# A change to a kernel

A Trainium2 kernel in raw Bass. Each change is traced through the code before it is run; then its result is given, and at the end why.

## The inputs

From the reference program:

~~~python
D_MODEL = 1024
BATCH = 1
SEQ = 1024
DEPTH = 2
DEC_BATCH = 1
DEC_SEQ = 32
PAST_LEN = 2048
CHUNK = 64
A_HEADS = 4
A_HEAD_DIM = 64
A_WIDTH = A_HEADS * A_HEAD_DIM
A_CHUNK = 128
B_HEADS = 8
B_KV_HEADS = 2
HEAD_DIM = 64
B_WIDTH = B_HEADS * HEAD_DIM
B_KV_WIDTH = B_KV_HEADS * HEAD_DIM
IDX_HEADS = 4
IDX_DIM = 64
TOPK_MAX = 256
Q_BLOCK = 128
ROPE_THETA = 10000.0
C_GROUPS = 4
C_WIDTH = 256
CONV_WIDTH = 31
MIX_WIDTH = A_WIDTH + B_WIDTH + C_WIDTH
D_FF = -(-(8 * D_MODEL) // (3 * 256)) * 256
N_MOD = 6
EPS = 1e-6
IN_SIZES = (2 * A_WIDTH, B_WIDTH, B_KV_WIDTH, B_KV_WIDTH, IDX_HEADS * IDX_DIM, IDX_DIM, IDX_HEADS, 2 * C_WIDTH)
N_IN = 2 * A_WIDTH + B_WIDTH + 2 * B_KV_WIDTH + IDX_HEADS * IDX_DIM + IDX_DIM + IDX_HEADS + 2 * C_WIDTH
kernel_name = 'hybrid_streaming_encoder_step'
_drawn_inputs = setup_inputs
def setup_inputs(seed: int = 0) -> dict:
    key = jax.random.key(seed)
    kk = jax.random.split(key, 26)
    nrm = lambda k, shape, s: jax.random.normal(k, shape, jnp.float32) * s
    return {
        'x_prompt': nrm(kk[0], (BATCH, SEQ, D_MODEL), 1.0),
        'x_sample': nrm(kk[1], (DEC_BATCH, DEC_SEQ, D_MODEL), 1.0),
        'cache_k': nrm(kk[2], (DEPTH, DEC_BATCH, PAST_LEN, B_KV_HEADS, HEAD_DIM), 1.0),
        'cache_v': nrm(kk[3], (DEPTH, DEC_BATCH, PAST_LEN, B_KV_HEADS, HEAD_DIM), 1.0),
        'cache_kidx': nrm(kk[4], (DEPTH, DEC_BATCH, PAST_LEN, IDX_DIM), 1.0),
        'state_conv': nrm(kk[5], (DEPTH, DEC_BATCH, CONV_WIDTH - 1, C_WIDTH), 0.5),
        'c_prompt': nrm(kk[6], (BATCH, D_MODEL), 1.0),
        'c_sample': nrm(kk[7], (DEC_BATCH, D_MODEL), 1.0),
        'w_ada': nrm(kk[8], (DEPTH, D_MODEL, N_MOD * D_MODEL), 0.5 * D_MODEL ** -0.5),
        'b_ada': nrm(kk[9], (DEPTH, N_MOD * D_MODEL), 0.01),
        'g_norm1': 1.0 + nrm(kk[10], (DEPTH, D_MODEL), 0.01),
        'g_norm2': 1.0 + nrm(kk[11], (DEPTH, D_MODEL), 0.01),
        'w_in': nrm(kk[12], (DEPTH, D_MODEL, N_IN), D_MODEL ** -0.5),
        'w_spatial': nrm(kk[13], (DEPTH, A_HEADS, A_CHUNK, A_CHUNK), A_CHUNK ** -0.5),
        'b_spatial': 1.0 + nrm(kk[14], (DEPTH, A_HEADS, A_CHUNK), 0.1),
        'w_dw': nrm(kk[15], (DEPTH, CONV_WIDTH, C_WIDTH), CONV_WIDTH ** -0.5),
        'b_dw': nrm(kk[16], (DEPTH, C_WIDTH), 0.01),
        'g_cnorm': 1.0 + nrm(kk[17], (DEPTH, C_WIDTH), 0.01),
        'w_out': nrm(kk[18], (DEPTH, MIX_WIDTH, D_MODEL), MIX_WIDTH ** -0.5),
        'w_gate': nrm(kk[19], (DEPTH, D_MODEL, D_FF), D_MODEL ** -0.5),
        'w_up': nrm(kk[20], (DEPTH, D_MODEL, D_FF), D_MODEL ** -0.5),
        'w_down': nrm(kk[21], (DEPTH, D_FF, D_MODEL), D_FF ** -0.5),
        'g_final': 1.0 + nrm(kk[22], (D_MODEL,), 0.01),
    }
def setup_inputs(seed=0):
    import zlib
    import numpy as np
    out = dict(_drawn_inputs(seed))
    spreads = {}
    factors = {'b_ada': 3.325,
     'g_norm1': 4.915,
     'g_norm2': 8.0,
     'b_spatial': 3.802,
     'b_dw': 8.0,
     'g_cnorm': 8.0,
     'g_final': 5.646}
    for name, (base, spread) in spreads.items():
        noise = np.random.default_rng([zlib.crc32(name.encode()), seed]).standard_normal(out[name].shape)
        drawn = base * np.exp(spread * noise) if base else spread * noise
        out[name] = __import__('jax').numpy.asarray(drawn.astype(out[name].dtype))
    for name, factor in factors.items():
        out[name] = (out[name] * factor).astype(out[name].dtype)
    return out
~~~

## The kernel

This version passes the check below. Parts that the changes do not touch are left out, as marked.

~~~python
from contextlib import ExitStack
import numpy as np
import concourse.bass as bass
from concourse import mybir
ALU = mybir.AluOpType
ACT = mybir.ActivationFunctionType
AX = mybir.AxisListType
F32 = mybir.dt.float32
F32R = mybir.dt.float32r
BF16 = mybir.dt.bfloat16
U32 = mybir.dt.uint32
P = 128
D = 1024
KD = D // P
SEQ, DEC, PAST = 1024, 32, 2048
TOK = SEQ + DEC
NT, TW = 3, TOK // 3
DEPTH = 2
# ... lines 19 to 49 left out
ORDER = [u for i in range(-1, QB) for u in
         [("L", n) for n, x in enumerate(L_UNITS) if x[0] == i + 1] + [("S", n) for n, x in enumerate(S_UNITS) if x[0] == i]]
PAIRS = (0, 4, 6)
PLACE = {u: PAIRS[at % 3] for at, u in enumerate(ORDER)}
IN_PLACE_BEFORE = {u: ORDER[at - 3] for at, u in enumerate(ORDER) if at >= 3}
# ... lines 55 to 71 left out
LN_EXP = "natural_log_exp_and_others"
# ... lines 73 to 77 left out
TILE = TOK * 4
ADA_PE, ADA_DVE = 3, 1
ADA_FIRST = 4 * (ADA_PE + ADA_DVE)
# ... lines 81 to 83 left out
    def __init__(self, sem, per_layer, first=0):
        self.sem, self.per_layer, self.first = sem, per_layer, first
    def at(self, l, n):
        assert not isinstance(n, int) or isinstance(l, int) or n + self.first > 0
        return l * self.per_layer + (n + self.first)
def build(nc, a, o):
    a, o = dict(a), dict(o)
    with ExitStack() as ctx:
        def signal(name, per_layer, first=0):
            return Signal(ctx.enter_context(nc.semaphore(name)), per_layer, first)
        base = nc.sbuf_base + (-nc.sbuf_base) % 64
        end = nc.sbuf_usable_end
        def place(name, off, shape, dt):
            size = int(np.prod(shape[1:])) * (2 if dt == BF16 else 4)
            assert base + off + size <= end, (name, base + off + size - end)
            return nc.alloc_sbuf_tensor_at(name, shape, dt, offset=base + off)
        X_O = 0
        H_O = X_O + KD * TILE
        RING_O = H_O + 2 * KD * TILE
        R_O = RING_O + 5 * 4096
        x = place("x", X_O, [P, KD, TOK], F32)
        h_hi = place("h_hi", H_O, [P, KD, TOK], F32R)
        h_lo = place("h_lo", H_O + KD * TILE, [P, KD, TOK], F32R)
        mix = place("mix", H_O, [P, KD, TOK], F32)
        W_O = H_O + KD * TILE
        vaug = place("vaug", W_O, [P, QB + 1, 2, P], F32)
        PT_O = W_O + (QB + 1) * 2 * P * 4
        vnat = place("vnat", PT_O, [P, QB + 1, P], F32)
        gv = place("gv", X_O, [P, 2, TOK], F32)
        gu = place("gu", X_O + 2 * TILE, [P, 2, TOK], F32)
        hp = place("hp", X_O + 4 * TILE, [P, 2, HPW], F32)
        cy = place("cy", X_O + 4 * TILE, [P, 2, TOK], F32)
        sg = place("sg", X_O + 4 * TILE + 2 * HPW * 4, [P, TOK], F32)
        wsp = place("wsp", X_O + 5 * TILE + 2 * HPW * 4, [P, 4, P], F32)
        assert X_O + 5 * TILE + 2 * HPW * 4 + 2048 <= H_O
        w_raw = place("w_raw", RING_O, [P, KD, P], F32)
        w_hi = [place(f"w_hi{s}", RING_O + 4096 * (1 + s), [P, KD, P], F32R) for s in range(2)]
        w_lo = [place(f"w_lo{s}", RING_O + 4096 * (3 + s), [P, KD, P], F32R) for s in range(2)]
        w_ada0 = [place(f"w_ada0_{s}", o, [P, 4, D], F32) for s, o in enumerate((H_O, H_O + 16384, R_O, R_O + 16384))]
        q = place("q", R_O, [P, 4, TOK], F32)
        k = place("k", R_O + 4 * TILE, [P, TOK], F32)
        vT = place("vT", R_O + 5 * TILE, [P, TOK], F32)
        hT = place("hT", R_O, [P, 2, HPB, CB], F32)
        CW_O = R_O + 2 * HPW * 4
        cw = [place(f"cw{s}", CW_O + s * 4096, [P, 8, P], F32) for s in range(CONV_SLOTS)]
        kic = place("kic", CW_O + 8192, [P, PAST], F32)
        assert CW_O + CONV_SLOTS * 4096 <= R_O + 6 * TILE
        ada_row = [place(f"ada_row{s}", R_O + 8 * TILE + s * 2048, [2, 4 * P], F32) for s in range(2)]
        qi = place("qi", R_O + 6 * TILE, [P, 2, TOK], F32)
        ki = place("ki", R_O + 8 * TILE, [P, TOK], F32)
        notsel = place("notsel", R_O + 6 * TILE, [P, SC_AT[-1]], BF16)
        SC_O = R_O + 9 * TILE
        score = place("score", SC_O, [P, SC_AT[-1]], F32)
        kcache = place("kcache", SC_O, [P, PAST], F32)
        vcache = place("vcache", SC_O + PAST * 4, [P, PAST // P, 2, P], F32)
        Z_O = SC_O + SC_AT[-1] * 4
        swapped = place("swapped", Z_O, [P, TOK], F32)
        wiT = place("wiT", Z_O + ZB, [P, TOK], F32)
        co = place("co", Z_O + ZB, [P, SEQ // CB + 1, CB], F32)
        st_tmp = place("st_tmp", Z_O + ZB, [P, TOK], F32)
        rank = place("rank", Z_O, [P, SEQ], F32)
        rank_samp = place("rank_samp", SC_O, [P, SAMPLE_KEYS], F32)
        CS_O = Z_O + 2 * ZB
        cossin = place("cossin", CS_O, [P, 2, TOK], F32)
        negmax = place("negmax", CS_O, [P, 8, P], F32R)
        recip = place("recip", CS_O + 4096, [64, 2, 512], F32)
        ada_later = [place(f"ada_later{s}", o, [P, D], F32)
                     for s, o in enumerate((X_O, X_O + 4096, X_O + 4 * TILE + 2 * HPW * 4))]
        ada_prod = [place(f"ada_prod{s}", X_O + 8192 + s * 4096, [P, D], F32) for s in range(2)]
        w_ada = [place(f"w_ada{s}", CS_O + s * 4096, [P, D], F32) for s in range(2)]
        junk = place("junk", Z_O - 4 * D, [P, D], F32)
        sq = [place(f"sq{s}", H_O + (KD + 5 + s) * TILE, [P, TOK], F32) for s in range(2)]
        sumsq = place("sumsq", H_O + (KD + 7) * TILE, [P, TOK], F32)
        rstd = place("rstd", R_O + 3 * TILE, [P, TOK], F32)
        xn = [place(f"xn{s}", R_O + (4 + s) * TILE, [P, TOK], F32) for s in range(2)]
        hf = [place(f"hf{s}", R_O + (6 + s) * TILE, [P, TOK], F32) for s in range(2)]
        m_hi = place("m_hi", R_O, [P, KD, TOK], F32R)
        m_lo = place("m_lo", R_O + KD * TILE, [P, KD, TOK], F32R)
        a_hi = place("a_hi", R_O, [P, GROUPS[0], TOK], F32R)
        a_lo = place("a_lo", R_O + GROUPS[0] * TILE, [P, GROUPS[0], TOK], F32R)
        silu = place("silu", R_O + 2 * GROUPS[0] * TILE, [P, TOK], F32)
        act_f = place("act_f", R_O + (2 * GROUPS[0] + 1) * TILE, [P, TOK], F32)
        at = [CS_O + 2 * TILE]
        def small(name, shape, dt):
            t = place(name, at[0], shape, dt)
            at[0] += int(np.prod(shape[1:])) * (2 if dt == BF16 else 4)
            at[0] += -at[0] % 32
            return t
        vec = small("vec", [P, V_COLS], F32)
        con = small("con", [P, C_COLS], F32)
        q_samp = small("q_samp", [P, 4 * DEC], F32)
        qi_samp = small("qi_samp", [P, 2 * DEC], F32)
        ones_r = small("ones_r", [P, P], F32R)
        neg_ident = small("neg_ident", [P, 4, P], BF16)
        neg_fold = small("neg_fold", [DEC, 4, DEC], BF16)
        notsel_diag = small("notsel_diag", [P, P], BF16)
        fold = small("fold", [P, DEC], F32)
        wsel = small("wsel", [P, DEC], F32)
        wcol = small("wcol", [P, 1], F32)
        wi = small("wi", [P, QB + 1, 4], F32)
        cond_in = small("cond_in", [P, KD, 2], F32)
        cond = small("cond", [P, KD, 2], F32)
        mod_raw = small("mod_raw", [P, 2, 48], F32)
        mod = small("mod", [P, 6, KD, 2], F32)
        gain = small("gain", [P, 2, KD, 2], F32)
        eps = small("eps", [P, 1], F32)
        cond_row = small("cond_row", [P, 2, D], F32)
        smax2 = small("smax2", [P, 2, 2, 8], F32)
        smax_s = small("smax_s", [P, 2, N_SL + 1], F32)
        probs = [small(f"probs{s}", [P, 2, 512], F32) for s in range(2)]
# ... lines 194 to 203 left out
        ps = ctx.enter_context(nc.psum_tensor("ps", [P, 8, 512], F32))
# ... lines 205 to 207 left out
        def tiles3(bank):
            return ps[:, bank:bank + NT, 0:TW]
        def as3(ap):
# ... lines 211 to 217 left out
        DMA = 16
# ... lines 219 to 222 left out
        vec_loaded = signal("vec_loaded", DMA)
# ... lines 224 to 228 left out
        ada0_row = signal("ada0_row", 0)
        ada0_turned = signal("ada0_turned", 0)
# ... lines 231 to 236 left out
        ada_used = signal("ada_used", 48, 2)
# ... lines 238 to 240 left out
        sumsq_ready = signal("sumsq_ready", 2)
        rms_summed = signal("rms_summed", 2)
        rstd_ready = signal("rstd_ready", 2)
# ... lines 244 to 324 left out
        DOTS = [(n, i, c, min(512, (i + 1) * P - c), hp) for n, i in enumerate(SEARCHED)
# ... lines 326 to 328 left out
        def settle(eng):
            eng.sem_inc(carried.sem, 1)
# ... lines 331 to 333 left out
        def _(sp):
# ... lines 335 to 338 left out
            sp.dma_start(w_ada0[0][:], a["w_ada"][DEPTH - 1, 4 * ADA_PE:ADA_FIRST].rearrange("m p k -> p m k")).then_inc(ada0_loaded[0].sem, 16)
            for l in range(DEPTH):
# ... lines 341 to 344 left out
                def load_ada(m, slot):
                    sp.wait_ge(ada_used.sem, ada_used.at(l, m - 1))
# ... lines 347 to 350 left out
                if l:
                    sp.wait_ge(ada_used.sem, ada_used.at(l, 0))
                settle(sp)
                sp.dma_start(vec[:], a["vec"][l]).then_inc(vec_loaded.sem, 16)
# ... lines 355 to 411 left out
                if l == 0:
                    for m in range(ADA_FIRST, 48):
# ... lines 414 to 416 left out
                        sp.dma_start(ada_later[n % ADA_SLOTS][:], a["w_ada"][DEPTH - 1, m]).then_inc(later_loaded[n % ADA_SLOTS].sem, 16)
# ... lines 418 to 436 left out
                for g, nf in enumerate(GROUPS):
# ... lines 438 to 452 left out
            for i in range(KD):
                sp.wait_ge(h_hi_ready.sem, h_hi_ready.at(DEPTH, i + 1))
                sp.dma_start(o["y"][:, i], hf[i % 2][:]).then_inc(y_stored[i % 2].sem, 16)
            for s in range(2):
                sp.wait_ge(y_stored[s].sem, KD // 2 * 16)
            for done in (ki_stored, kv_stored, av_stored, conv_stored):
                sp.wait_ge(done.sem, done.at(DEPTH, 0))
        @block.gpsimd
        def _(pool):
            for l in range(DEPTH):
# ... lines 463 to 488 left out
                        nc.gpsimd.affine_select(out=wsp[:], in_=wsp[:], compare_op=ALU.is_ge, fill=0.0, base=0,
                                                pattern=[[0, 4], [1, P]], channel_multiplier=-1).then_inc(wsp_masked.sem, 1)
                    if j - 2 in (S_CG0, S_CG1):
                        m = (S_CG0, S_CG1).index(j - 2)
                        pool.wait_ge(z_act.sem, z_act.at(l, COPIED.index(j - 2) + 1))
                        for dst, t0, n in ((HP0, 0, SEQ), (HPS, SEQ, DEC)):
                            last = nc.gpsimd.tensor_tensor(hp[:, m, dst:dst + n], hp[:, m, dst:dst + n], sg[:, t0:t0 + n], ALU.mult)
                        last.then_inc(hp_ready.sem, 1)
                rotate(6)
                rotate(7)
                split_lo(FIRST_OUT, 0)
                pool.wait_ge(w_used.sem, w_used.at(l, IN_STRIPS))
                nc.gpsimd.memset(vaug[:, :, :, HD:P], 1.0).then_inc(vaug_ones.sem, 1)
                if l == 0:
                    for n in range(48 - ADA_FIRST):
                        m = ADA_FIRST + n
                        pool.wait_ge(later_loaded[n % ADA_SLOTS].sem, (n // ADA_SLOTS + 1) * 16)
                        w = ada_later[n % ADA_SLOTS]
                        if n >= 2:
                            pool.wait_ge(later_used.sem, n - 1)
                        for c, dst in enumerate((ada_prod[n % 2], w)):
                            last = nc.gpsimd.tensor_tensor(dst[:], w[:], cond_row[:, c, :], ALU.mult)
                        last.then_inc(later_times.sem, 1)
                split_lo(FIRST_OUT + 1, 1)
                with pool.Fori(0, (STRIPS - FIRST_OUT - 2) // 2) as n:
                    for e in range(2):
                        split_lo(n * 2 + (FIRST_OUT + 2 + e), e)
        @block.scalar
        def _(act):
            def power(dst, src, exponent, bias, scale, view=lambda v: v):
                nc.scalar.activation(view(dst), src, ACT.Ln, bias=bias, scale=scale)
                act.drain()
# ... lines 521 to 533 stand in the diff
                        if kk >= 2:
                            act.wait_ge(y_stored[kk % 2].sem, 16 * (kk // 2))
                        nc.scalar.mul(hf[kk % 2][:], xn[kk % 2][:], con[:, C_GF + kk:C_GF + kk + 1])\
                            .then_inc(h_hi_ready.sem, 1)
                        continue
                    if kk >= 2:
                        act.wait_ge(h_ready.sem, h_ready.at(l, c0 + kk - 1))
                    if kk == 0 and which == 0:
                        act.wait_ge(mod_ready.sem, mod_ready.at(l, 1))
                    for c, (t0, t1) in enumerate(((0, SEQ), (SEQ, TOK))):
                        nc.scalar.activation(hf[kk % 2][:, t0:t1], xn[kk % 2][:, t0:t1], ACT.Identity,
                                             bias=mod[:, 3 * which, kk, c:c + 1], scale=gain[:, which, kk, c:c + 1])
                    act.drain()
                    nc.scalar.copy(h_hi[:, kk, :], hf[kk % 2][:]).then_inc(h_hi_ready.sem, 1)
            def split_hi(l, j, slot):
                act.wait_ge(w_loaded.sem, w_loaded.at(l, (j + 1) * 16))
                if isinstance(j, int) and j == FIRST_OUT:
                    act.wait_ge(w_used.sem, w_used.at(l, j))
                else:
                    act.wait_ge(w_used.sem, w_used.at(l, j - 1))
                nc.scalar.copy(w_hi[slot][:], w_raw[:]).then_inc(w_hi_ready.sem, 1)
            def square_fed(l, kk, n, e):
                act.wait_ge(x_fed.sem, x_fed.at(l, n))
                act.wait_ge(sq_taken.sem, sq_taken.at(l, kk + (KD - 1)))
                square(kk, e)
            act.wait_ge(const_loaded.sem, 32)
            nc.scalar.activation(cond[:], cond_in[:], ACT.Silu).then_inc(cond_ready.sem, 1)
            def ada_row_out(n):
                act.wait_ge(ada0_pe.sem, n + 1)
                if n >= 2:
                    act.wait_ge(ada0_turned.sem, n - 1)
                nc.scalar.copy(ada_row[n % 2][:], ps[0:2, n % 2, :]).then_inc(ada0_row.sem, 1)
            for n in range(ADA_PE):
                act.dma_start(w_ada0[1 + n][:], a["w_ada0"][4 * n:4 * n + 4].rearrange("m p k -> p m k")).then_inc(ada0_loaded[1 + n].sem, 16)
            act.wait_ge(consts_made.sem, 1)
            act.wait_ge(x_loaded.sem, 16)
            for kk in range(KD):
                if kk >= 2:
                    act.wait_ge(sq_taken.sem, kk - 1)
                square(kk, kk % 2)
            act.wait_ge(row_loaded.sem, 16)
# ... lines 575 to 580 stand in the diff
                split_hi(l, 1, 1)
                n_dots = 0
                def relu_step(n, heads, w):
                    act.wait_ge(dots_ready.sem, dots_ready.at(l, n + 1))
                    if 2 <= n < N_DOTS + 2:
                        act.wait_ge(relu_taken.sem, relu_taken.at(l, n - 1))
                    nc.scalar.activation(relu[n % 2][:, 0:heads, 0:w], ps[:, 6:6 + heads, 0:w], ACT.Relu).then_inc(relu_ready.sem, 1)
                def count(step, scores):
                    act.wait_ge(cand_ready.sem, cand_ready.at(l, step + 1))
                    for n in scores:
                        rows = P if n < PSRCH else DEC
                        last = nc.scalar.activation(notsel[0:rows, SC_AT[n]:SC_AT[n + 1]],
                                                    score[0:rows, SC_AT[n]:SC_AT[n + 1]], ACT.Sign, scale=-1.0,
                                                    bias=s_cand[0:rows, n:n + 1].bitcast(F32),
                                                    accum_out=s_cnt[0:rows, n:n + 1])
                    last.then_inc(counted.sem, 1)
                def square_centred(s):
                    act.wait_ge(st_cent.sem, st_cent.at(l, s + 1))
                    if s:
                        act.wait_ge(st_done.sem, st_done.at(l, s))
                    for src, tmp, _ in stat_parts(s):
                        last = nc.scalar.activation(tmp, src, ACT.Square)
                    last.then_inc(st_sq.sem, 1)
                def deviation(s):
                    act.wait_ge(st_var.sem, st_var.at(l, s + 1))
                    for _, tmp, var in stat_parts(s):
                        nc.scalar.activation(tmp, var, ACT.Ln, bias=eps[:, 0:1], scale=1.0)
                    act.drain()
                    for _, tmp, _ in stat_parts(s):
                        last = nc.scalar.activation(tmp, tmp, ACT.Exp, scale=-0.5)
                    last.then_inc(st_rstd.sem, 1)
                searched = 0
                for j in range(IN_STRIPS):
                    bank = strip_bank(j)
                    if j == S_KIW:
                        act.wait_ge(w_used.sem, w_used.at(l, j + 1))
                        nc.scalar.copy(as3(wiT[64:68, :]), ps[64:68, bank:bank + NT, 0:TW]).then_inc(wi_rows.sem, 1)
                    if j in COPIED:
# ... lines 619 to 626 left out
                        elif j in (S_CG0, S_CG1):
                            if j == S_CG1:
                                act.wait_ge(hp_ready.sem, hp_ready.at(l, 1))
                            nc.scalar.activation(as3(sg[:]), tiles3(bank), ACT.Sigmoid).then_inc(z_act.sem, 1)
                        elif j == S_V:
                            nc.scalar.copy(as3(vT[:]), tiles3(bank)).then_inc(z_act.sem, 1)
                        else:
                            dst = {S_AV0: gv[:, 0, :], S_AV1: gv[:, 1, :], S_AU0: gu[:, 0, :], S_AU1: gu[:, 1, :]}[j]
                            nc.scalar.activation(as3(dst), tiles3(bank), ACT.Gelu).then_inc(z_act.sem, 1)
                    if j + 2 <= FIRST_OUT - 1:
                        split_hi(l, j + 2, j % 2)
                    if j == S_AU1:
                        nc.scalar.preload_act_table_set(LN_EXP)
# ... lines 640 to 680 left out
                for t, (i, kb) in enumerate(S_UNITS):
# ... lines 682 to 689 left out
                    if l == 0 and 0 <= t - ADA_FROM < 48 - ADA_FIRST:
                        n = t - ADA_FROM
                        act.wait_ge(later_times.sem, n + 1)
                        for c, src in enumerate((ada_prod[n % 2], ada_later[n % ADA_SLOTS])):
                            last = nc.scalar.activation(src[:], src[:], ACT.Copy, accum_out=mod_raw[:, c, ADA_FIRST + n:ADA_FIRST + n + 1])
# ... lines 695 to 698 left out
                for t, (c, w) in enumerate(SAMPLE_CHUNKS):
# ... lines 700 to 721 left out
                for g, nf in enumerate(GROUPS):
                    with act.Fori(0, nf) as f:
# ... lines 724 to 726 left out
                        nc.scalar.activation(as3(silu[:]), tiles3(0), ACT.Silu).then_inc(silu_ready.sem, 1)
# ... lines 728 to 740 left out
            act.wait_ge(x_fed.sem, x_fed.at(DEPTH, 0))
            norm(DEPTH, 0, final=True)
        @block.tensor
        def _(pe):
            def rms(l, which):
                pe.wait_ge(sumsq_ready.sem, sumsq_ready.at(l, which + 1))
                for t in range(NT):
                    last = nc.tensor.matmul(ps[:, 3 + t, 0:TW], ones, sumsq[:, t * TW:(t + 1) * TW],
                                            start=True, stop=True)
                last.then_inc(rms_summed.sem, 1)
            def strip(l, j, slot, bank, nk, hi, lo, k_ready=None, beside=None):
                pe.wait_ge(w_ready.sem, w_ready.at(l, j + 1))
                for kk in range(nk):
                    if k_ready is not None:
                        pe.wait_ge(k_ready[0].sem, k_ready[0].at(l, k_ready[1] + kk + 1))
                    for p, (wt, mv) in enumerate(((w_hi, hi), (w_hi, lo), (w_lo, hi))):
                        for t in range(NT):
                            last = nc.tensor.matmul(ps[:, bank + t, 0:TW], wt[slot][:, kk, :],
                                                    mv[:, kk, t * TW:(t + 1) * TW],
                                                    start=(kk == 0 and p == 0), stop=(kk == nk - 1 and p == 2))
                    if kk == nk - 1:
                        last.then_inc(w_used.sem, 1)
                    if beside is not None:
                        beside(kk)
            pe.wait_ge(const_loaded.sem, 32)
            pe.wait_ge(cond_ready.sem, 1)
            pe.wait_ge(consts_made.sem, 1)
            def turn_ada(n):
                pe.wait_ge(ada0_row.sem, n + 1)
                for e in range(4):
                    m = 4 * n + e
                    last = nc.tensor.matmul(ps[:, 7, 2 * m:2 * m + 2], ada_row[n % 2][:, e * P:(e + 1) * P], ident[0:2, 0:2],
                                            start=True, stop=True)
                last.then_inc(ada0_turned.sem, 1)
            for n in range(ADA_PE):
                pe.wait_ge(ada0_loaded[1 + n].sem, 16)
                if n >= 2:
                    pe.wait_ge(ada0_row.sem, n - 1)
                for kk in range(KD):
                    last = nc.tensor.matmul(ps[0:2, n % 2, :], cond[:, kk, :],
                                            w_ada0[1 + n][:, :, kk * P:(kk + 1) * P],
                                            start=(kk == 0), stop=(kk == KD - 1))
# ... lines 783 to 791 stand in the diff
                        pe.wait_ge(relu_ready.sem, relu_ready.at(l, n))
                    for e in range(2):
                        r = slice(64 * e, 64 * e + 64)
                        last = nc.tensor.matmul(ps[:, 6 + e, 0:w], qi[r, pr, i * P:(i + 1) * P], ki[r, c:c + w], start=True, stop=True)
                    last.then_inc(dots_ready.sem, 1)
                def sample_dots(c):
                    w = samp_chunks[c][1]
                    pe.wait_ge(relu_ready.sem, relu_ready.at(l, N_DOTS + c))
                    if c == 0:
                        pe.wait_ge(kic_loaded.sem, kic_loaded.at(l, 32))
                    settle(pe)
                    for e in range(2):
                        r = slice(64 * e, 64 * e + 64)
                        keys = kic[r, 512 * c:512 * c + 512] if c < 4 else ki[r, SEQ:TOK]
                        last = nc.tensor.matmul(ps[r, 6, 0:w], qi_samp[r, :], keys, start=True, stop=True)
                    last.then_inc(dots_ready.sem, 1)
                def sample_sum(c):
                    w = samp_chunks[c][1]
                    pe.wait_ge(relu_ready.sem, relu_ready.at(l, N_DOTS + c + 1))
                    if c >= 1:
                        pe.wait_ge(samp_taken.sem, samp_taken.at(l, c))
                    nc.tensor.matmul(ps[0:DEC, 7, 0:w], wsel[:], relu[(N_DOTS + c) % 2][:, 0, 0:w],
                                     start=True, stop=True).then_inc(samp_sum.sem, 1)
                def convolve(n):
                    m, group = n // 8, n // 2
                    pe.wait_ge(cw_loaded[n % CONV_SLOTS].sem, cw_loaded[n % CONV_SLOTS].at(l, (n // CONV_SLOTS + 1) * 16))
                    if n % 8 == 0:
                        pe.wait_ge(hp_turned.sem, hp_turned.at(l, m + 1))
                    if n == 0:
                        pe.wait_ge(samp_taken.sem, samp_taken.at(l, 5))
                    if n % 2 == 0 and group >= 2:
                        pe.wait_ge(conv_taken.sem, conv_taken.at(l, group - 1))
# ... lines 824 to 980 left out
                for c, (c0, w) in enumerate(SAMPLE_CHUNKS):
# ... lines 982 to 1025 left out
                        for n in range(2):
                            vals = vcache[:, c0 // P + kb, n, :] if c0 < PAST else vaug[0:DEC, QB, n, :]
                            last = nc.tensor.matmul(ps[:, 3 + n, 0:P], vals, probs[(N_S + t) % 2][0:rows, n, kb * P:(kb + 1) * P],
                                                    start=(c0 + kb == 0), stop=(c0 >= PAST))
                    last.then_inc(pv_used.sem, 1)
                for t in range(N_SS):
                    sst(t)
                    if t >= 1:
                        spv(t - 1)
                spv(N_SS - 1)
                pe.wait_ge(o_taken.sem, o_taken.at(l, QB + 1))
                for j in range(2):
                    strip(l, FIRST_OUT + j, j, 3 * j, KD, m_hi, m_lo, (m_ready, 0) if j == 0 else None)
                with pe.Fori(1, KD // 2) as d:
                    for e in range(2):
                        pe.wait_ge(x_mixed.sem, x_mixed.at(l, d * 2 + (e - 1)))
                        strip(l, d * 2 + (FIRST_OUT + e), e, 3 * e, KD, m_hi, m_lo)
                rms(l, 1)
                for g, nf in enumerate(GROUPS):
                    with pe.Fori(0, nf) as f:
                        for e, taken in enumerate((silu_ready, act_ready)):
                            pe.wait_ge(x_fed.sem, x_fed.at(l, KD * g))
                            pe.wait_ge(taken.sem, taken.at(l, f + G_BLOCK[g]))
                            strip(l, f * 2 + (G_STRIP[g] + e), e, 3 * e, KD, h_hi, h_lo,
                                  (h_ready, KD) if (g, e) == (0, 0) else None)
                    with pe.Fori(0, KD // 2) as d:
                        for e in range(2):
                            pe.wait_ge(x_fed.sem, x_fed.at(l, d * 2 + (KD * g + e - 1)))
                            strip(l, d * 2 + (G_STRIP[g] + 2 * nf + e), e, 3 * e, nf, a_hi, a_lo,
                                  (a_ready, G_BLOCK[g]) if e == 0 else None)
            rms(DEPTH, 0)
        @block.vector
# ... lines 1058 to 1071 stand in the diff
                        nc.vector.tensor_tensor(xn[kk % 2][:], x[:, kk, :], rstd[:], ALU.mult).then_inc(xn_ready.sem, 1)
                    if kk >= 1 and not final:
                        dve.wait_ge(h_hi_ready.sem, h_hi_ready.at(l, c0 + kk))
                        nc.vector.tensor_tensor(h_lo[:, kk - 1, :], hf[(kk - 1) % 2][:], h_hi[:, kk - 1, :].bitcast(F32),
                                                ALU.subtract).then_inc(h_ready.sem, 1)
            def add_square(value, e):
                dve.wait_ge(sq_ready.sem, value)
                nc.vector.tensor_tensor(sumsq[:], sumsq[:], sq[e][:], ALU.add).then_inc(sq_taken.sem, 1)
                dve.drain()
            def modulate(w, m):
                for c in range(2):
                    last = nc.vector.scalar_tensor_tensor(out=junk[:] if c == 0 else w, in0=w, scalar=1.0,
                                                          in1=cond_row[:, c, :], op0=ALU.mult, op1=ALU.mult,
                                                          accum_out=mod_raw[:, c, bass.ds(m, 1)])
                return last
            def next_layer(l, f, c):
                slot = c % 2
                dve.wait_ge(ada_loaded[slot].sem, ada_loaded[slot].at(l, (f + (c // 2 + 1)) * 16))
                modulate(w_ada[slot][:], f * 2 + c).then_inc(ada_used.sem, 1)
                dve.drain()
            def modulation(l, which, s0, s1):
                b_ada = vec[:, V_BADA + KD * s0:V_BADA + KD * s1].rearrange("p (s k) -> p s k", k=KD)
                for c in range(2):
                    nc.vector.tensor_tensor(mod[:, s0:s1, :, c], mod_raw[:, c, KD * s0:KD * s1].rearrange("p (s k) -> p s k", k=KD),
                                            b_ada, ALU.add)
                dve.drain()
                g0 = (V_G1, V_G2)[which]
                for c in range(2):
                    last = nc.vector.scalar_tensor_tensor(out=gain[:, which, :, c], in0=mod[:, 3 * which + 1, :, c],
                                                          scalar=1.0, in1=vec[:, g0:g0 + KD], op0=ALU.add, op1=ALU.mult)
                last.then_inc(mod_ready.sem, 1)
            dve.wait_ge(const_loaded.sem, 32)
            nc.vector.memset(eps[:], EPS)
            nc.vector.memset(score[:], 0.0)
            nc.vector.memset(s_cnt[:], 0.0)
            nc.vector.memset(w_raw[:], 0.0)
            nc.vector.tensor_copy(ones_r[:], ones)
            for b in range(4):
                nc.vector.tensor_scalar(neg_ident[:, b, :], ident, -BIG, None, ALU.mult)
                nc.vector.tensor_scalar(neg_fold[:, b, :], ident[0:DEC, 0:DEC], -BIG, None, ALU.mult)
                nc.vector.tensor_copy(fold[DEC * b:DEC * (b + 1), :], ident[DEC * b:DEC * (b + 1), DEC * b:DEC * (b + 1)])
            nc.vector.tensor_copy(notsel_diag[:], con[:, C_NSD:C_NSD + P])
            dve.drain()
            dve.sem_inc(consts_made.sem, 1)
            for passed in (x_fed, w_ready, w_used, w_used, silu_ready, act_ready):
                dve.sem_inc(passed.sem, 1)
            dve.wait_ge(x_loaded.sem, 16)
            nc.vector.memset(sumsq[:], 0.0)
# ... lines 1120 to 1134 stand in the diff
                norm(l, 0)
                def rotate(bank, rows, dst, before):
                    z = ps[0:rows, bank:bank + NT, 0:TW]
                    nc.vector.tensor_tensor(as3(dst), z, as3(cos[0:rows, :]), ALU.mult)
                    if before is not None:
                        dve.wait_ge(before[0].sem, before[0].at(l, before[1]))
                    nc.vector.stream_shuffle(as3(swapped[0:rows, :]), z, swap_pairs).then_inc(z_rot.sem, 1)
                def count(out_col, n, scalar, compare):
                    rows = P if n < NSRCH - 1 else DEC
                    nc.vector.tensor_scalar(notsel[0:rows, SC_AT[n]:SC_AT[n + 1]], score[0:rows, SC_AT[n]:SC_AT[n + 1]],
                                            scalar, None, compare, ALU.add, accum_out=out_col[0:rows, n:n + 1])
                def start_search(n0, n1):
                    for n in range(n0, n1):
                        count(s_cnt, n, 0.0, ALU.is_ge)
                    dve.drain()
                    nc.vector.tensor_scalar(s_tmp[:, n0:n1], s_cnt[:, n0:n1], float(TOPK), None, ALU.is_ge)
                    dve.drain()
                    nc.vector.tensor_scalar(s_sgn[:, n0:n1], s_tmp[:, n0:n1], 2.0, -1.0, ALU.mult, ALU.add)
                    for need, c in ((s_rank, C_WK), (s_need, C_WK + 2 * NSRCH)):
                        nc.vector.tensor_tensor(need[:, n0:n1], s_tmp[:, n0:n1], con[:, c + n0:c + n1], ALU.mult)
                    dve.drain()
                    for need, c in ((s_rank, C_WK + NSRCH), (s_need, C_WK + 3 * NSRCH)):
                        nc.vector.tensor_tensor(need[:, n0:n1], need[:, n0:n1], con[:, c + n0:c + n1], ALU.add)
                    nc.vector.memset(s_thr[:, n0:n1], 0)
                    nc.vector.memset(s_bit[:], 1 << 30)
                    turn(n0, n1)
                    dve.drain()
                def turn(n0, n1):
                    for n in range(n0, n1):
                        rows = P if n < NSRCH - 1 else DEC
                        sc = score[0:rows, SC_AT[n]:SC_AT[n + 1]]
                        nc.vector.tensor_scalar(sc, sc, s_sgn[0:rows, n:n + 1], None, ALU.mult)
# ... lines 1167 to 1258 left out
                for j in range(IN_STRIPS):
# ... lines 1260 to 1271 left out
                    if j == S_QI1:
# ... lines 1273 to 1278 left out
                        for r, h in enumerate((0, 2, 1, 3)):
# ... lines 1280 to 1298 left out
                    if j == 6:
                        for sn, i in enumerate(SEARCHED):
# ... lines 1301 to 1304 left out
                    if j + 1 == SAMPLE_IN:
                        for c, (c0, w) in enumerate(samp_chunks):
# ... lines 1307 to 1346 left out
                def maxima(i, searched):
                    smax = smax2[:, i % 2]
                    units = [s for s, u in enumerate(L_UNITS) if u[0] == i]
                    beat = len(units) // 4
                    for at, s in enumerate(units):
# ... lines 1352 to 1409 left out
                for c, (c0, w) in enumerate(SAMPLE_CHUNKS):
# ... lines 1411 to 1419 left out
                if l == 0:
                    dve.wait_ge(later_used.sem, 48 - ADA_FIRST)
                    modulation(l, 1, 2, 6)
# ... lines 1423 to 1426 left out
                def add_gated(which, d, bank, done):
                    for c, dst, src in (
# ... lines 1429 to 1431 left out
                        last = nc.vector.scalar_tensor_tensor(out=dst, in0=src, scalar=mod[:, which, d, c:c + 1],
# ... lines 1433 to 1445 left out
                for g, nf in enumerate(GROUPS):
                    with dve.Fori(0, nf) as f:
                        dve.wait_ge(w_used.sem, w_used.at(l, f * 2 + (G_STRIP[g] + 2)))
                        dve.wait_ge(silu_ready.sem, silu_ready.at(l, f + (G_BLOCK[g] + 1)))
                        nc.vector.tensor_tensor(as3(act_f[:]), as3(silu[:]), tiles3(3), ALU.mult).then_inc(act_ready.sem, 1)
# ... lines 1451 to 1466 left out
            norm(DEPTH, 0, final=True)
# ... lines 1468 to 1470 left out
def _rotary():
    half = HD // 2
    inv = np.power(np.float64(10000.0), (np.float32(-2.0) * np.arange(half, dtype=np.float32) / np.float32(HD))
# ... lines 1474 to 1479 left out
def kernel(**inputs):
# ... lines 1481 to 1491 left out
    w_in = np.zeros((DEPTH, IN_STRIPS, P, KD, P), np.float32)
    for j, c in enumerate(cols):
        w_in[:, j, :, :, 0:len(c)] = A["w_in"][:, :, c].reshape(DEPTH, KD, P, len(c)).transpose(0, 2, 1, 3)
    rows = np.concatenate([np.arange(256)] + [256 + h * HD + np.arange(HD) for b in range(4) for h in (b, 4 + b)]
                          + [768 + np.arange(256)])
    def strips(w, kb):
        return w.reshape(DEPTH, kb, P, -1, P).transpose(0, 3, 2, 1, 4)
    def by_part(v):
        return v.reshape(DEPTH, -1, P).transpose(0, 2, 1)
    bs = A["b_spatial"].reshape(DEPTH, 2, 2, 1, P)
    bs = np.broadcast_to(bs, (DEPTH, 2, 2, HD, P)).reshape(DEPTH, 2, P, P).transpose(0, 2, 1, 3).reshape(DEPTH, P, 2 * P)
    bdw = np.repeat(A["b_dw"].reshape(DEPTH, 2, 4, CB).transpose(0, 2, 1, 3).reshape(DEPTH, 4, 2 * CB), CB, 1)
# ... lines 1504 to 1508 left out
    taps = taps.reshape(2, 4, 8, 4, DEPTH, 2, CB, CB)
    convw = np.zeros((DEPTH, 2, 8, 4, CB, 4, 2, 4, CB), np.float32)
    for b in range(4):
        convw[:, :, :, b, :, :, :, b, :] = taps[:, b].transpose(3, 0, 1, 5, 2, 4, 6)
    convw = convw.reshape(DEPTH, CONV_LOADS, P, 8, P)
# ... lines 1514 to 1519 left out
    for n, w in enumerate(WIDTHS):
# ... lines 1521 to 1526 left out
    arrays = {
# ... lines 1528 to 1533 left out
        "w_ada": np.roll(A["w_ada"].transpose(0, 2, 1).reshape(DEPTH, 48, P, D), -1, 0),
        "w_ada0": strips(A["w_ada"], KD)[0, 0:4 * ADA_PE].reshape(4 * ADA_PE, P, D),
        "cond_row": np.broadcast_to(np.stack([A["c_prompt"][0], A["c_sample"][0]])[None], (P, 2, D)),
# ... lines 1537 to 1542 left out
        "kcache": ck.transpose(0, 2, 3, 1).reshape(DEPTH, P, PAST),
        "vcache": A["cache_v"][:, 0].reshape(DEPTH, PAST // P, P, 2, HD).transpose(0, 2, 1, 3, 4),
        "state": A["state_conv"][:, 0].reshape(DEPTH, CW - 1, 2, P).transpose(0, 3, 2, 1),
    }
    arrays = {f"in_{n}": np.ascontiguousarray(v) for n, v in arrays.items()}
    shapes = {"ki": (DEPTH, HD, TOK), "k": (DEPTH, P, TOK), "v": (DEPTH, P, TOK), "av": (DEPTH, P, 2, DEC),
              "cp": (DEPTH, P, 2, CW - 1), "cs": (DEPTH, P, 2, CW - 1), "y": (P, KD, TOK)}
# ... lines 1550 to 1556 left out
    y = got["y"].transpose(2, 1, 0).reshape(TOK, D)
    back = np.argsort(pair)
    kk = got["k"].reshape(DEPTH, 2, HD, TOK)[:, :, back].transpose(0, 3, 1, 2)
    vv = got["v"].reshape(DEPTH, 2, HD, TOK).transpose(0, 3, 1, 2)
    ki = got["ki"][:, back].transpose(0, 2, 1)
    cp, cs = (got[n].transpose(0, 3, 2, 1).reshape(DEPTH, 1, CW - 1, 256) for n in ("cp", "cs"))
    av = got["av"].transpose(0, 3, 2, 1).reshape(DEPTH, 1, DEC, 256)
# ... lines 1564 to 1566 left out
~~~

## The check

Each version is built for the chip and then run in the instruction-level simulator with its race detector on. The run must end, and the outputs must be finite and agree with the reference within bounds. A version can fail by a data race, a semaphore race, a deadlock, NaN or inf, wrong values, a read of memory that it has not written, or a refusal by the build. The simulator fills memory that was never written with NaN and refuses most reads of bytes that still belong to an earlier tile.

## Change 1, to the kernel above

~~~diff
--- before.py
+++ after.py
@@ -521,13 +521,16 @@
                 return nc.scalar.activation(dst, dst, ACT.Exp, scale=exponent)
             def square(kk, e):
                 nc.scalar.activation(sq[e][:], x[:, kk, :], ACT.Square).then_inc(sq_ready.sem, 1)
+            def find_rstd(l, which):
+                nc.scalar.preload_act_table_set(LN_EXP)
+                act.wait_ge(rms_summed.sem, rms_summed.at(l, which + 1))
+                power(rstd[:], tiles3(3), -0.5, eps[:, 0:1], 1.0 / D, as3).then_inc(rstd_ready.sem, 1)
             def norm(l, which, final=False):
                 c0 = KD * which
                 if which == 0 and not final:
                     split_hi(l, 0, 0)
-                nc.scalar.preload_act_table_set(LN_EXP)
-                act.wait_ge(rms_summed.sem, rms_summed.at(l, which + 1))
-                power(rstd[:], tiles3(3), -0.5, eps[:, 0:1], 1.0 / D, as3).then_inc(rstd_ready.sem, 1)
+                if (l, which) != (0, 0):
+                    find_rstd(l, which)
                 for kk in range(KD):
                     act.wait_ge(xn_ready.sem, xn_ready.at(l, c0 + kk + 1))
                     if final:
@@ -575,6 +578,8 @@
             nc.scalar.activation(cond_row[:], cond_row[:], ACT.Silu).then_inc(row_ready.sem, 1)
             for n in range(ADA_PE):
                 ada_row_out(n)
+                if n == 1:
+                    find_rstd(0, 0)
             for l in range(DEPTH):
                 act.wait_ge(x_fed.sem, x_fed.at(l, 0))
                 norm(l, 0)
@@ -783,9 +788,12 @@
                 last.then_inc(ada0_pe.sem, 1)
                 if n >= 1:
                     turn_ada(n - 1)
+                if n == 1:
+                    rms(0, 0)
             turn_ada(ADA_PE - 1)
             for l in range(DEPTH):
-                rms(l, 0)
+                if l:
+                    rms(l, 0)
                 def dots(n):
                     _, i, c, w, pr = DOTS[n]
                     if n >= 1:
@@ -1058,14 +1066,21 @@
         def _(dve):
             def norm(l, which, final=False):
                 c0 = KD * which
-                dve.sem_inc(sumsq_ready.sem, 1)
-                if which == 0 and not final:
+                if (l, which) != (0, 0):
+                    dve.sem_inc(sumsq_ready.sem, 1)
+                if which == 0 and 0 < l < DEPTH:
                     dve.wait_ge(vec_loaded.sem, vec_loaded.at(l, 16))
                     modulation(l, 0, 0, 2)
-                    if l:
-                        modulation(l, 1, 2, 6)
+                    modulation(l, 1, 2, 6)
                 dve.wait_ge(rstd_ready.sem, rstd_ready.at(l, which + 1))
                 for kk in range(KD + 1):
+                    if (l, which, kk) == (0, 0, 1):
+                        dve.wait_ge(ada0_turned.sem, ADA_PE)
+                        nc.vector.tensor_copy(mod_raw[:, :, 0:4 * ADA_PE],
+                                              ps[:, 7, 0:8 * ADA_PE].rearrange("p (m c) -> p c m", c=2)).then_inc(ada_used.sem, 2)
+                        dve.drain()
+                        dve.wait_ge(vec_loaded.sem, vec_loaded.at(l, 16))
+                        modulation(l, 0, 0, 2)
                     if kk < KD:
                         if kk >= 2:
                             dve.wait_ge(h_hi_ready.sem, h_hi_ready.at(l, c0 + kk - 1))
@@ -1120,15 +1135,12 @@
             dve.drain()
             for kk in range(KD):
                 add_square(kk + 1, kk % 2)
+            dve.sem_inc(sumsq_ready.sem, 1)
             dve.wait_ge(row_ready.sem, 1)
             dve.wait_ge(ada0_loaded[0].sem, 16)
             for e in range(4):
                 modulate(w_ada0[0][:, e], 4 * ADA_PE + e)
                 dve.drain()
-            dve.wait_ge(ada0_turned.sem, ADA_PE)
-            nc.vector.tensor_copy(mod_raw[:, :, 0:4 * ADA_PE],
-                                  ps[:, 7, 0:8 * ADA_PE].rearrange("p (m c) -> p c m", c=2)).then_inc(ada_used.sem, 2)
-            dve.drain()
             cos = cossin[:, 0, :]
             swap_pairs = [i ^ 1 for i in range(32)]
             for l in range(DEPTH):
~~~

### Trace

**1. The diff, hunk by hunk.**
- ACT `norm`: the Ln/Exp sequence becomes `find_rstd(l, which)`, skipped inside `norm` for (0, 0). It touches `rstd`, PSUM banks 3 to 5, `rms_summed` and `rstd_ready`.
- ACT prologue: `find_rstd(0, 0)` is called after `ada_row_out(1)`.
- PE prologue: `rms(0, 0)` is called after `turn_ada(0)` in trip n = 1, and the layer loop keeps `rms(l, 0)` only for l > 0. It touches `sumsq` and banks 3 to 5.
- DVE `norm`: no `sumsq_ready` increment for (0, 0). The wait for `ada0_turned`, the bank 7 copy, the `ada_used` increment and `modulation(0, 0, 0, 2)` move to kk = 1.
- DVE prologue: `sumsq_ready` is incremented after the squares, and the bank 7 copy is removed.

**2. Semaphore totals.** `sumsq_ready` has two counts a layer. The increments now come from the prologue (1), norm(0,1) (2), norm(1,0) (3), norm(1,1) (4) and norm(2,0) final (5). The PE waits are 1, 2, 3, 4 and 5, so they match. `rms_summed` and `rstd_ready` also keep one increment per norm, in the same order. `mod_ready` for layer 0 still reaches 1 from `modulation(l, 0, 0, 2)`, and `modulation(l, 1, 2, 6)` for layer 0 stays at its later place. For l = 1 both calls remain, and final is excluded by `0 < l < DEPTH`.

**3. Can the prologue lock?** PE trip by trip:
- n = 0 fills bank 0.
- n = 1 fills bank 1. `turn_ada(0)` waits for `ada0_row` 1, then `rms(0,0)` waits for `sumsq_ready` 1.
- n = 2 waits for `ada0_loaded[3]` and `ada0_row` 1, fills bank 0, then turns 1 and 2.

ACT does the squares, then `ada_row_out(0)`, `ada_row_out(1)`, `find_rstd` (wait `rms_summed` 1), and `ada_row_out(2)` (wait `ada0_pe` 3, `ada0_turned` 1).

DVE reaches the `sumsq_ready` increment after eight `add_square` calls, which need only ACT's squares. These lie ahead of ACT's row copies. At kk = 1 DVE waits for `ada0_turned` 3, which needs PE and ACT work that waits for nothing in DVE's norm. ACT's kk = 0 trip waits for `mod_ready` 1, which DVE issues at kk = 1 before it waits for anything of ACT's h output. There is no cycle.

**4. Is `sumsq` complete when PE reads it?** `add_square` ends in `dve.drain()`, and the sem_inc follows the eighth drain. The count cannot arrive before the sums are written.

**5. PSUM.** `rms(0,0)` writes banks 3, 4 and 5. The row matmuls use banks 0 and 1, and the turns use bank 7. ACT reads banks 3 to 5 only after `rms_summed`, which sits on the last matmul; matmuls complete in program order. Bank 0 in trip n = 2 is rewritten after `ada0_row` 1. DVE's bank 7 read follows `ada0_turned` 3, and PE's first strip needs `h_ready`, which DVE raises after that copy. No two engines meet in a bank here.

**6. SBUF bytes of the early `rstd`.** What else occupies that space during the prologue? The sizes are:
- `TILE = TOK * 4` = 1056 * 4 = 4224.
- `rstd` is at `R_O + 3 * TILE`, that is R_O + 12672 up to R_O + 16896.
- `w_ada0` has [P, 4, D] F32 = 16384 bytes each, at `(H_O, H_O + 16384, R_O, R_O + 16384)`.
- `w_ada0[2]` is R_O .. R_O + 16384, and `w_ada0[3]` is R_O + 16384 .. R_O + 32768.

So `rstd` covers the last 3712 bytes of `w_ada0[2]` and the first 512 bytes of `w_ada0[3]`.

`w_ada0[2]` is read by PE in trip n = 1, whose last matmul increments `ada0_pe` to 2. ACT passed `ada_row_out(1)`'s wait for 2 before `find_rstd`, so that part is ordered.

`w_ada0[3]` is read by PE in trip n = 2 through `w_ada0[1 + n][:, :, kk * P:(kk + 1) * P]`. At kk = 0 and m = 0 this reads floats 0 to 127, exactly the 512 shared bytes. ACT writes them with the Ln and the Exp of `power(rstd[:], ...)`, after waiting only for `ada0_pe` 2 and `rms_summed` 1. Both come from PE instructions issued before trip n = 2. PE's trip n = 2 waits for `ada0_loaded[3]` 16 and `ada0_row` 1, neither of which waits for or follows `find_rstd`. PE may therefore read those weights before, during or after the write.

**7. The load into the same bytes.** The DMA into `w_ada0[3]` was issued earlier on ACT's own queue. ACT never waits for `ada0_loaded[3]` before `find_rstd`. The Trainium skill's DMA page makes the full completion semaphore the sign that data has landed, so issue order is no protection. The DMA's write and ACT's write are also unordered.

**8. DVE's xn at kk = 0.** `xn[0]` is R_O + 16896 .. R_O + 21120, inside `w_ada0[3]`. The kk = 0 multiply waits for `rstd_ready` 1 and now comes before the `ada0_turned` wait, which sits at kk = 1. DVE can hence write `xn[0]` while PE's trip n = 2 reads those bytes. That is a second unordered pair. Formerly the copy's wait for `ada0_turned` 3 stood ahead of all of this. `hf[0]` (R_O + 25344 onward) is written only after `mod_ready` 1, which follows `ada0_turned` 3, so it is ordered.

**9. The moved copy.** `mod_raw` is written, drained, and then read by `modulation`, with `vec_loaded` awaited between. One PSUM input at 4 bytes, output in SBUF: legal. The `ada_used` increment of 2 only comes later.

**10. Weighing.** The semaphore counts and progress hold. The overlap of `rstd` with the first 512 bytes of `w_ada0[3]` has no ordering on any schedule, against both the PE read and the DMA write, and `xn[0]` adds a possible second conflict. Values could be spoiled too, but the race detector should meet the unordered access first. The forecast is a data race in SBUF.

Verdict before the run: it fails with a data race (chance of passing: 3 in 100).

### Result

The version failed with a data race.

~~~text
RaceCondition: Single-core race (core 0)
WRITE(rstd_107) without proper synchronization with prior op READ(w_ada0_3_69) which is PE instruction #24, but this WRITE is only synchronized with PE instructions through #23.
Prior Instruction I-3910 :  PE Matmult wait:S[ada0_row]>=1 out=[dt.float32@ps_set:[[4096, 2], [1, 512]]] in=[dt.float32@w_ada0_3_69_set:[[4096, 128], [1024, 4], [1, 128]], dt.float32@cond_131_set:[[16, 128], [1, 2]]] start_tensor_calc=True stop_tensor_calc=False tile_size=(128, 32) tile_position=(0, 0) 
Current Instruction I-1641 : ACT Activation wait:S[rms_summed]>=1 out=[dt.float32@rstd_107_set:[[1056, 128], [1, 1056]]] in=[dt.float32@ps_set+1536:[[4096, 128], [512, 3], [1, 352]], dt.float32@eps_135_set:[[1, 128], [1, 1]], 0.0009765625, 0] func=ActivationFunctionType.Ln 
~~~

## Trying a fix

Steps 6 to 8 found this fault. The message's WRITE(rstd_107) is `find_rstd`'s Ln. Its READ(w_ada0_3_69), PE instruction #24, is trip n = 2's row matmul; the write is ordered only through #23. A repair must free `rstd` and `xn` bytes before trip 2. Reordering the buffers keeps the early call.

~~~diff
--- before.py
+++ after.py
@@ -120,5 +120,5 @@
         w_hi = [place(f"w_hi{s}", RING_O + 4096 * (1 + s), [P, KD, P], F32R) for s in range(2)]
         w_lo = [place(f"w_lo{s}", RING_O + 4096 * (3 + s), [P, KD, P], F32R) for s in range(2)]
-        w_ada0 = [place(f"w_ada0_{s}", o, [P, 4, D], F32) for s, o in enumerate((H_O, H_O + 16384, R_O, R_O + 16384))]
+        w_ada0 = [place(f"w_ada0_{s}", o, [P, 4, D], F32) for s, o in enumerate((H_O, R_O, R_O + 16384, H_O + 16384))]
         q = place("q", R_O, [P, 4, TOK], F32)
         k = place("k", R_O + 4 * TILE, [P, TOK], F32)
~~~

Trips 0 and 1 now read the two buffers at R_O, and `ada0_pe` 2 precedes `find_rstd`. `rstd_ready` carries that order to `xn[0]`, and the awaited loads have landed. Trip 2 reads H_O + 16384, which `h_hi` overwrites only after `mod_ready` 1, hence after `ada0_turned` 3. Space and counts do not change. The risk is an unprinted early user of the H_O bytes, or another fault behind this one; a pass is likely. Chance of passing: 86 in 100.

The patched version passed the check.

The pass confirms that the check finds no race with `rstd` and `xn[0]` off trip n = 2's buffer; the patched version was not run on a chip. The patch cures the fault, keeps all of the change and adds no wait. The cause's "A repair must free `rstd` and `xn` bytes before trip 2" is too strong: calling `find_rstd` after `ada_row_out(2)` would also order both writes, later.

## Why change 1 failed

The deciding rule comes from the message and the code's waits: a write by one engine needs a wait that covers another engine's earlier read of the same bytes. Before the change, Ln stood in `norm`, after `ada_row_out(2)` had waited for `ada0_pe` 3. A chip can be harmed: the Trainium skill's architecture page has engines run independently unless semaphores order them. Not run on a chip.

The trace in hindsight. Step 6 decided it: the 512-byte overlap, and waits reaching only `ada0_pe` 2 and `rms_summed` 1. Steps 3 and 5 lean on left-out lines: the weight loads behind `split_hi`, and whether PE's first strip is given `h_ready` at all. Steps 7 and 8 hold by the printed code but are not named by the message. In the patched version neither pair remains, since trip n = 2's buffer now lies at `H_O + 16384` and the buffers under `rstd` and `xn[0]` are loaded and read by trips 0 and 1. No run tested those two pairs alone.

To carry over. When work is moved ahead of the last trip of a prologue loop, list the byte ranges its outputs share with buffers that later trips still load or read, and check that its waits cover those trips, or that the loads of those trips wait for the last use of its outputs. Where neither holds, a buffer that shares no bytes with the outputs also removes the race.
